# A change to a kernel

A Trainium2 kernel in Tile. Each change is traced through the code before it is run; then its result is given, and at the end why.

## The inputs

From the reference program:

~~~python
D_MODEL = 1024
BATCH = 1
SEQ = 2048
DEPTH = 1
MEM_TOKENS = 256
ROPE_THETA = 10000.0
RMS_EPS = 1e-6
Q_BLOCK = 128
NEG_INF = -1e30
MLA_HEADS = 8
Q_LORA = 256
KV_LORA = 128
MLA_NOPE = 64
MLA_ROPE = 32
MLA_QK = MLA_NOPE + MLA_ROPE
MLA_V = 64
MLA_W = MLA_HEADS * MLA_V
DIFF_HEADS = 4
DIFF_D = 32
DIFF_V = 2 * DIFF_D
DIFF_W = DIFF_HEADS * DIFF_V
MEM_HEADS = 4
MEM_D = 64
MEM_W = MEM_HEADS * MEM_D
D_MIX = MLA_W + DIFF_W + MEM_W
IN_SPLITS = [
    Q_LORA,
    KV_LORA,
    MLA_ROPE,
    DIFF_HEADS * 2 * DIFF_D,
    DIFF_HEADS * 2 * DIFF_D,
    DIFF_W,
    MEM_W,
    D_MIX,
]
D_IN = int(sum(IN_SPLITS))
IN_OFFSETS = [int(v) for v in np.cumsum(IN_SPLITS)[:-1]]
kernel_name = "hymba_mla_diffattn_memory_block"
_drawn_inputs = setup_inputs
def setup_inputs(seed: int = 0) -> dict:
    key = jax.random.key(seed)
    ks = jax.random.split(key, 24)
    f32 = jnp.float32
    def nrm(k, shape, fan_in):
        return jax.random.normal(k, shape, f32) * (fan_in ** -0.5)
    def gain(k, shape):
        return 1.0 + 0.01 * jax.random.normal(k, shape, f32)
    x = jax.random.normal(ks[0], (BATCH, SEQ, D_MODEL), f32)
    mem = jax.random.normal(ks[1], (BATCH, MEM_TOKENS, D_MODEL), f32)
    offsets = jax.random.randint(ks[2], (BATCH, 1), 0, 4096, dtype=jnp.int32)
    positions = offsets + jnp.arange(SEQ, dtype=jnp.int32)[None, :]
    return {
        "x": x,
        "mem": mem,
        "positions": positions,
        "norm_g": gain(ks[3], (DEPTH, D_MODEL)),
        "w_in": nrm(ks[4], (DEPTH, D_MODEL, D_IN), D_MODEL),
        "mla_q_norm_g": gain(ks[5], (DEPTH, Q_LORA)),
        "mla_kv_norm_g": gain(ks[6], (DEPTH, KV_LORA)),
        "w_uq": nrm(ks[7], (DEPTH, Q_LORA, MLA_HEADS * MLA_QK), Q_LORA),
        "w_ukv": nrm(ks[8], (DEPTH, KV_LORA, MLA_HEADS * (MLA_NOPE + MLA_V)), KV_LORA),
        "mla_qn_g": gain(ks[9], (DEPTH, MLA_QK)),
        "mla_kn_g": gain(ks[10], (DEPTH, MLA_QK)),
        "diff_qn_g": gain(ks[11], (DEPTH, DIFF_D)),
        "diff_kn_g": gain(ks[12], (DEPTH, DIFF_D)),
        "diff_lambda": 0.1 * jax.random.normal(ks[13], (DEPTH, 4, DIFF_D), f32),
        "diff_subln_g": gain(ks[14], (DEPTH, DIFF_V)),
        "mem_norm_g": gain(ks[15], (DEPTH, D_MODEL)),
        "w_mem_kv": nrm(ks[16], (DEPTH, D_MODEL, 2 * MEM_W), D_MODEL),
        "mem_qn_g": gain(ks[17], (DEPTH, MEM_D)),
        "mem_kn_g": gain(ks[18], (DEPTH, MEM_D)),
        "w_out": nrm(ks[19], (DEPTH, D_MIX, D_MODEL), D_MIX),
    }
def setup_inputs(seed=0):
    import zlib
    import numpy as np
    out = dict(_drawn_inputs(seed))
    spreads = {}
    factors = {'norm_g': 8.0,
     'mla_q_norm_g': 8.0,
     'mla_kv_norm_g': 8.0,
     'mla_qn_g': 8.0,
     'mla_kn_g': 8.0,
     'diff_qn_g': 8.0,
     'diff_kn_g': 8.0,
     'diff_subln_g': 8.0,
     'mem_norm_g': 8.0,
     'mem_qn_g': 8.0,
     'mem_kn_g': 8.0}
    for name, (base, spread) in spreads.items():
        noise = np.random.default_rng([zlib.crc32(name.encode()), seed]).standard_normal(out[name].shape)
        drawn = base * np.exp(spread * noise) if base else spread * noise
        out[name] = __import__('jax').numpy.asarray(drawn.astype(out[name].dtype))
    for name, factor in factors.items():
        out[name] = (out[name] * factor).astype(out[name].dtype)
    return out
~~~

## The kernel

This version passes the check below. Parts that the changes do not touch are left out, as marked.

~~~python
import math
from contextlib import ExitStack
import numpy as np
import concourse.bass as bass
import concourse.tile as tile
from concourse import mybir
from concourse.masks import make_causal_mask, make_identity, make_lower_triangular
from concourse._compat import with_exitstack
F32 = mybir.dt.float32
F16 = mybir.dt.float16
BF16 = mybir.dt.bfloat16
I32 = mybir.dt.int32
AF = mybir.ActivationFunctionType
ALU = mybir.AluOpType
AX = mybir.AxisListType
P = 128
S = 2048
NT = S // P
NB = 4
DM = 1024
NK = DM // P
EPS = 1e-6
NEG = -1.0e30
WS = 64.0
MS = 32.0
LAM_INIT = 0.8 - 0.6 * math.exp(-0.3 * 0)
def _bc(ap, axis, n):
    ap = ap.unsqueeze(axis)
    shape = list(ap.shape)
    shape[axis] = n
    return ap.broadcast_to(shape)
@with_exitstack
def hybrid_block(ctx: ExitStack, tc: tile.TileContext, x, mem, positions, norm_g, w_in, mla_q_norm_g,
# ... lines 34 to 36 left out
    V, A, G, T, SP = nc.vector, nc.scalar, nc.gpsimd, nc.tensor, nc.sync
    cst = ctx.enter_context(tc.tile_pool(name="cst", bufs=1))
    big = ctx.enter_context(tc.tile_pool(name="big", bufs=22))
    kvp = ctx.enter_context(tc.tile_pool(name="kvp", bufs=5))
    wk = ctx.enter_context(tc.tile_pool(name="wk", bufs=1))
    sm = ctx.enter_context(tc.tile_pool(name="sm", bufs=2))
    dr = ctx.enter_context(tc.tile_pool(name="dr", bufs=1, space=bass.MemoryType.DRAM))
    ps_p = ctx.enter_context(tc.tile_pool(name="ps_p", bufs=2, space=bass.MemoryType.PSUM))
    ps_e = ctx.enter_context(tc.tile_pool(name="ps_e", bufs=3, space=bass.MemoryType.PSUM))
    ps_s = ctx.enter_context(tc.tile_pool(name="ps_s", bufs=2, space=bass.MemoryType.PSUM))
    ps_v = ctx.enter_context(tc.tile_pool(name="ps_v", bufs=1, space=bass.MemoryType.PSUM))
    def stack(shape, name):
        return wk.tile(shape, F16, tag="s2", name=name, bufs=6)
    def bigt(shape, name):
        return big.tile(shape, F16, tag="big", name=name)
    ident = cst.tile([P, P], BF16, name="ident")
    make_identity(nc, ident)
    mask_t = cst.tile([P, P], BF16, name="mask_t")
    make_lower_triangular(nc, mask_t, val=NEG, diag=False)
    mask_e = cst.tile([P, P], BF16, name="mask_e")
    make_causal_mask(nc, mask_e, mask_val=NEG)
    mz = [cst.tile([P, 100], F16, name=f"mz{i}") for i in range(2)]
    for z in mz:
        G.memset(z, 0.0)
    mhalf = cst.tile([P, 1], F32, name="mhalf")
    G.memset(mhalf, -0.5)
    halfpi = cst.tile([P, 1], F32, name="halfpi")
    G.memset(halfpi, math.pi / 2)
    def gain_cols(src, n, name, scale=None, eng=None):
        t = cst.tile([P, n], F32, name=name)
        (eng or SP).dma_start(t, src[0].rearrange("(k p) -> p k", p=P))
        if scale is not None:
            V.tensor_scalar_mul(t, t, scale)
        return t
    def gain_row(src, n, name):
        t = cst.tile([P, n], F32, name=name)
        SP.dma_start(t, src.broadcast_to([P, n]))
        return t
    gx = gain_cols(norm_g, NK, "gx", WS)
    gm = gain_cols(mem_norm_g, NK, "gm", WS, G)
    def rstd_of(ss, shape, name, tag="rstd", eps=EPS):
        r = sm.tile([P, 32 if tag == "rstd" else 8], F32, tag=tag, name=name)
        n = int(np.prod(shape))
        rv = r[:, 0:n]
        if len(shape) == 2:
            rv = rv.rearrange("p (a b) -> p a b", b=shape[1])
        G.tensor_scalar(rv, ss, eps, None, ALU.add)
        m = mhalf
        if len(shape) == 2:
            m = m.unsqueeze(2)
        G.tensor_tensor(rv, rv, m.broadcast_to([P] + list(shape)), ALU.pow)
        return rv
    def stage(name, pool=None):
        if pool is big:
            return big.tile([P, DM], F32, tag="big", name=name)
        if pool is kvp:
            return kvp.tile([P, DM], F32, tag="kT", name=name)
        return wk.tile([P, DM], F32, tag="f4", name=name, bufs=2)
    turned = []
    MPACE = 3
    PACE, NPACE = 6, 6
    def load(dst, src, pace=PACE):
        if 0 < len(turned) < 2 * NPACE:
            with tc.issue_after(turned[max(0, len(turned) - pace)].ins):
                SP.dma_start(dst, src)
        else:
            SP.dma_start(dst, src)
    def fetch_rows(src, name, pool=None, pace=PACE):
        xt = stage(f"xt_{name}", pool)
        load(xt, src, pace)
        return xt
    def turn(dst, src):
        for h in range(2):
            ps = ps_e.tile([P, 512], F32, tag="pe", name="pt")
            for k in range(4):
                T.matmul(ps[:, k * P:k * P + P], lhsT=src[:, (4 * h + k) * P:(4 * h + k + 1) * P], rhs=ident,
                         start=(k == 0), stop=(k == 3), skip_group_check=True)
            d = dst[:, 4 * h:4 * h + 4].rearrange("p k c -> p (k c)")
            last = V.tensor_copy(d, ps) if h else A.activation(d, ps, AF.Copy)
        return last
    def normed_t(xt, name, on_pe=False):
        hi = stack([P, DM], f"xh_{name}")
        ss = sm.tile([P, 1], F32, tag="ss1", name=f"ss_{name}")
        A.activation(hi, xt, AF.Square, scale=1.0 / math.sqrt(DM), accum_out=ss)
        r = rstd_of(ss, [1], f"r_{name}", "rstd_x")
        A.activation(hi, xt, AF.Copy, scale=r)
        ht = bigt([P, 2, NK, P], f"ht_{name}")
        turned.append(turn(ht[:, 0], hi) if on_pe else SP.dma_start_transpose(ht[:, 0], hi))
        lo = stack([P, DM], f"xl_{name}")
        V.scalar_tensor_tensor(lo, xt, r, hi, ALU.mult, ALU.subtract)
        turned.append(turn(ht[:, 1], lo) if on_pe else SP.dma_start_transpose(ht[:, 1], lo))
        return ht
    def load_w(w, cols, gains, name, out, pool=None, ahead=2, pace=PACE):
        n = sum(c for _, c in cols)
        kpu = 2 if n > 256 else 4
        def fetch(i):
            st = stage(f"wst_{name}{i}", pool).rearrange("p (k c) -> p k c", k=2)
            at = 0
            for c0, c in cols:
                load(st[:, :, at:at + c], w[0, 2 * i * P:(2 * i + 2) * P, c0:c0 + c].rearrange("(k p) c -> p k c", p=P), pace)
                at += c
            return st
        sts = [fetch(i) for i in range(ahead - 1)]
        yield 1.0
        for i in range(NK // 2):
            if i + ahead - 1 < NK // 2:
                sts.append(fetch(i + ahead - 1))
                yield 1.0
            st = sts[i]
            if 2 * i % kpu == 0:
                wt = bigt([P, kpu, 2, 1024 // kpu], f"w_{name}{i}")
            for k in range(2):
                g = gains[:, 2 * i + k:2 * i + k + 1]
                dst = wt[:, (2 * i + k) % kpu]
                A.activation(dst[:, 0, :n], st[:, k, :n], AF.Copy, scale=g)
                V.scalar_tensor_tensor(dst[:, 1, :n], st[:, k, :n], g, dst[:, 0, :n], ALU.mult, ALU.subtract)
                out.append(dst)
            yield 1.0
    def project(ps, ht, units, n):
        for k in range(NK):
            wt = units[k]
            T.matmul(ps[:, :n], lhsT=ht[:, 0, k], rhs=wt[:, 0, :n], start=(k == 0), stop=False)
            T.matmul(ps[:, :n], lhsT=ht[:, 0, k], rhs=wt[:, 1, :n], start=False, stop=False)
            T.matmul(ps[:, :n], lhsT=ht[:, 1, k], rhs=wt[:, 0, :n], start=False, stop=(k == NK - 1))
    def project_block(hts, units, n, dst):
        for t in range(4):
            ps = ps_p.tile([P, 512], F32, tag="pp", name="pp")
            project(ps, hts[t], units, n)
            A.activation(dst[:, t, 0:n], ps[:, :n], AF.Copy, scale=1.0 / WS)
            yield 0.01 * n
    def new_qkv(name):
        return wk.tile([P, 4, 256], F32, tag="qkv", name=name, bufs=2)
    def tmp4(name):
        return wk.tile([P, 1024], F32, tag="t4", name=name, bufs=2)
    top = tc.cur_priority
    tc.cur_priority = top + 1000
    g_mk = gain_row(mem_kn_g, 64, "g_mk")
    g_mq = gain_row(mem_qn_g, 64, "g_mq")
    V.tensor_tensor(g_mk, g_mk, g_mq, ALU.mult)
    mk = []
    mv = kvp.tile([P, 2, 4, 130], F16, tag="V", name="mv", bufs=5)
    mem_left = [0]
    def mem_kv():
        units = []
        xts = []
        for t in range(2):
            xts.append(fetch_rows(mem[0, t * P:(t + 1) * P, :], f"m{t}", big, MPACE))
            yield 1.0
        yield from load_w(w_mem_kv, [(0, 512)], gm, "mkv", units, kvp, pace=MPACE)
        hts = []
        for t in range(2):
            hts.append(normed_t(xts[t], f"m{t}"))
            yield 1.0
        kv = tmp4("mem_kv").rearrange("p (t c) -> p t c", t=2)
        for t in range(2):
            ps = ps_p.tile([P, 512], F32, tag="pp", name="pp")
            project(ps, hts[t], units, 512)
            A.activation(kv[:, t, :], ps, AF.Copy, scale=1.0 / WS)
            yield 5.0
        sq = tmp4("mem_sq")[:, 0:512].rearrange("p (t c) -> p t c", t=2)
        A.activation(sq, kv[:, 0:2, 0:256], AF.Square, scale=1.0 / 8.0)
        ss = sm.tile([P, 8], F32, tag="yss", name="mem_ss")
# ... lines 199 to 206 left out
        s2 = stack([P, 8, 128], "mem_s2")
        A.activation(s1, _bc(kn, 2, 2), AF.Copy)
        V.tensor_tensor(s2[:, :, 0:64], kn, s1[:, :, 0, :], ALU.subtract)
        G.memset(s2[:, :, 64:128], MS)
        mk12 = kvp.tile([P, 2, 2, 4, P], F16, tag="kT", name="mk12")
# ... lines 212 to 214 left out
        vv = kv[:, 0:2, 256:512].rearrange("p t (h d) -> p t h d", d=64)
        A.activation(mv[:, :, :, 0:64], vv, AF.Copy)
        V.tensor_tensor(mv[:, :, :, 65:129], vv, mv[:, :, :, 0:64], ALU.subtract)
        G.memset(mv[:, :, :, 64:65], WS)
        mem_left.clear()
        yield 1.0
    cos_t = cst.tile([P, NT, 16], F32, name="cos_t")
    sin_t = cst.tile([P, NT, 16], F32, name="sin_t")
    def rope_tables():
# ... lines 224 to 239 left out
        magic = 12582912.0
        V.tensor_scalar(k, ang, 1.0 / math.pi, magic, ALU.mult, ALU.add)
        V.tensor_scalar_sub(k, k, magic)
        p1 = 201.0 / 64.0
# ... lines 244 to 246 left out
        p3 = math.pi - p1 - p2
        V.scalar_tensor_tensor(r, k, -p1, ang, ALU.mult, ALU.add)
        V.scalar_tensor_tensor(r, k, -p2, r, ALU.mult, ALU.add)
        V.scalar_tensor_tensor(r, k, -p3, r, ALU.mult, ALU.add)
        V.tensor_scalar(h, k, 0.5, -0.25, ALU.mult, ALU.add)
        V.tensor_scalar_add(h, h, magic)
        V.tensor_scalar_sub(h, h, magic)
        V.scalar_tensor_tensor(h, h, -2.0, k, ALU.mult, ALU.add)
        V.tensor_scalar(h, h, -2.0, 1.0, ALU.mult, ALU.add)
        V.scalar_tensor_tensor(w2[:, 0:256], r, -1.0, r, ALU.mult, ALU.max)
        A.activation(w2[:, 256:512], r, AF.Sin)
# ... lines 258 to 264 left out
    g_n = cst.tile([P, 64], F32, name="g_n")
    V.tensor_tensor(g_n, g_q[:, 0:64], g_k[:, 0:64], ALU.mult)
    g_wo = cst.tile([P, 1], F32, name="g_wo")
# ... lines 268 to 274 left out
    lams = cst.tile([P, 2], F32, name="lams")
    neglam = cst.tile([P, 1], F32, name="neglam")
# ... lines 277 to 280 left out
    V.tensor_scalar_sub(neglam, neglam, LAM_INIT)
    tc.cur_priority = top
    def rope_tabs(b, g, name):
        tb = wk.tile([P, 2, 4, 32], F32, tag="rtab", name=f"rt_{name}", bufs=1)
        c = cos_t[:, 4 * b:4 * b + 4, :]
        s = sin_t[:, 4 * b:4 * b + 4, :]
        g1, g2 = _bc(g[:, 0:16], 1, 4), _bc(g[:, 16:32], 1, 4)
        G.tensor_tensor(tb[:, 0, :, 0:16], c, g1, ALU.mult)
        G.tensor_tensor(tb[:, 0, :, 16:32], c, g2, ALU.mult)
        G.tensor_tensor(tb[:, 1, :, 0:16], s, g2, ALU.mult)
        G.tensor_tensor(tb[:, 1, :, 16:32], s, g1, ALU.mult)
        return tb
    def rope(dst, src, tb, nh, eng, name):
        tmp = tmp4(f"rtmp_{name}")[:, 0:128 * nh].rearrange("p (t h d) -> p t h d", t=4, d=32)
        C = _bc(tb[:, 0], 2, nh)
        Sn = _bc(tb[:, 1], 2, nh)
        eng.tensor_tensor(dst, src, C, ALU.mult)
        eng.tensor_tensor(tmp[..., 0:16], src[..., 16:32], Sn[..., 0:16], ALU.mult)
        eng.tensor_tensor(tmp[..., 16:32], src[..., 0:16], Sn[..., 16:32], ALU.mult)
        eng.tensor_tensor(dst[..., 0:16], dst[..., 0:16], tmp[..., 0:16], ALU.subtract)
        eng.tensor_tensor(dst[..., 16:32], dst[..., 16:32], tmp[..., 16:32], ALU.add)
    def rope_in_place(q, tb, nh, eng, tmp):
        tmp = tmp.rearrange("p (t h d) -> p t h d", t=4, d=32)
        C = _bc(tb[:, 0], 2, nh)
        Sn = _bc(tb[:, 1], 2, nh)
        eng.tensor_tensor(tmp[..., 0:16], q[..., 16:32], Sn[..., 0:16], ALU.mult)
        eng.tensor_tensor(tmp[..., 16:32], q[..., 0:16], Sn[..., 16:32], ALU.mult)
        eng.tensor_tensor(q, q, C, ALU.mult)
        eng.tensor_tensor(q[..., 0:16], q[..., 0:16], tmp[..., 0:16], ALU.subtract)
        eng.tensor_tensor(q[..., 16:32], q[..., 16:32], tmp[..., 16:32], ALU.add)
    zsc = dr.tile([3, P, NT, 2 * P], F32, name="zsc")
    part = dr.tile([P, NT, DM], F32, name="part")
    ysc = dr.tile([P, NB, 8, 1024], F16, name="ysc")
    hts = []
    def put_v(vt, ps):
        A.activation(vt[:, :, 0:64], ps, AF.Copy, scale=1.0 / WS)
        V.scalar_tensor_tensor(vt[:, :, 65:129], ps, 1.0 / WS, vt[:, :, 0:64], ALU.mult, ALU.subtract)
    def put_gate(z, ps):
        A.activation(z, ps, AF.Tanh, scale=0.5 / WS)
        V.scalar_tensor_tensor(z, z, 1.0, ps, ALU.add, ALU.mult)
    def new_qb(shape, name):
        return wk.tile(shape, F16, tag="qB", name=name, bufs=5)
    ready = set()
    EB = 1
    RP = 400
    class Step:
        pass
    def est_block(st, i, nmap, mrow, lhs, rhs):
        b = st.b
        mx = sm.tile([P, nmap, 4, 2], F32, tag="mx", name=f"mx{i}_{st.name}", bufs=2)
        fold = b >= EB
        for m in range(nmap):
            for t in range(4):
                if fold and t % 2 == 0:
                    er = wk.tile([P, 2, 512], BF16, tag="er", name="er", bufs=1)
                for c in range(b + 1):
                    ps = ps_e.tile([P, 512], F32, tag="pe", name="pe")
                    n = (4 if c < b else t + 1) * P
                    T.matmul(ps[:, 0:n], lhsT=lhs(m, t), rhs=rhs(m, c, n // P), start=True, stop=c < b)
                    if c == b:
                        T.matmul(ps[:, t * P:n], lhsT=ident, rhs=mask_e, start=False, stop=True)
                    if not fold:
                        V.reduce_max(mx[:, m, t, c:c + 1], ps[:, 0:n], axis=AX.X)
                    elif c == 0:
                        A.activation(er[:, t % 2], ps, AF.Copy)
                    else:
                        ec = wk.tile([P, 512], BF16, tag="ec", name="ec", bufs=4)
                        A.activation(ec[:, 0:n], ps[:, 0:n], AF.Copy)
                        V.tensor_tensor(er[:, t % 2, 0:n], er[:, t % 2, 0:n], ec[:, 0:n], ALU.max)
                    yield 0.5
                if fold and t % 2:
                    for n in (256, 128, 64):
                        V.tensor_tensor(er[:, :, 0:n], er[:, :, 0:n], er[:, :, n:2 * n], ALU.max)
                    V.reduce_max(mx[:, m, t - 1:t + 1, 0], er[:, :, 0:64], axis=AX.X)
            z = mz[0]
            mz.reverse()
            tc.cur_priority -= RP
            V.tensor_scalar_mul(z[:, 96:100], mx[:, m, :, 0], -1.0 / MS)
            ps = ps_e.tile([P, 512], F32, tag="pe", name="pr")
            for t in range(4):
                T.matmul(ps[0:97, t * P:t * P + P], lhsT=z[:, t:t + 97], rhs=ident, start=(t == 0), stop=(t == 3),
                         skip_group_check=True)
            A.activation(mrow(m), ps[96:97, :].rearrange("p (t k) -> p t k", k=P), AF.Copy)
            tc.cur_priority += RP
            yield 0.0
    def prep_d(st, units):
        g, b, nm = st.g, st.b, st.name
        qk = new_qkv(f"qkv_{nm}")[:, :, 0:256]
        vt = kvp.tile([P, 4, 2, 130], F16, tag="V", name=f"V_{nm}", bufs=5)
        st.z = wk.tile([P, 4, P], F32, tag="zt", name=f"zt_{nm}", bufs=3)
        G.memset(vt[:, :, :, 64:65], 1.0)
        for t in range(4):
            ps = ps_p.tile([P, 512], F32, tag="pp", name="pp")
            project(ps, hts[4 * b + t], units, 512)
            A.activation(qk[:, t], ps[:, 0:256], AF.Copy, scale=1.0 / WS)
            put_v(vt[:, t], ps[:, 256:384].rearrange("p (h d) -> p h d", d=64))
            put_gate(st.z[:, t], ps[:, 384:512])
            yield 5.1
        sq = tmp4(f"sq_{nm}")
        A.activation(sq.rearrange("p (t c) -> p t c", t=4), qk, AF.Square, scale=1.0 / math.sqrt(32))
        yield 1.0
        ss = sm.tile([P, 32], F32, tag="ss", name=f"ss_{nm}")
        V.reduce_sum(ss, sq.rearrange("p (a d) -> p a d", d=32), axis=AX.X)
        yield 1.0
        for w, gain in ((1, g_dk), (0, g_dq)):
            r4 = qk[:, :, 128 * w:128 * w + 128].rearrange("p t (m d) -> p t m d", d=32)
            rope_in_place(r4, rope_tabs(b, gain, f"{nm}{w}"), 4, V, sq[:, 512 * w:512 * w + 512])
            if w:
                r = rstd_of(ss, [32], f"r_{nm}").rearrange("p (t m) -> p t m", m=8)
            yield 2.0
        yield 1.0
        yield 1.0
        yield 1.0
        kT = kvp.tile([P, 2, 4, 2, P], F16, tag="kT", name=f"kT_{nm}")
        st.qs, st.qB = [], []
        for w in (1, 0):
            r3 = qk[:, :, 128 * w:128 * w + 128]
            r4 = r3.rearrange("p t (m d) -> p t m d", d=32)
            V.tensor_tensor(r4, r4, _bc(r[:, :, 4 * w:4 * w + 4], 3, 32), ALU.mult)
            yield 1.0
            for i in range(2):
                dst = stack([P, 4, 2, 4, 32], f"s{w}{i}_{nm}")
                src = r4[:, :, 2 * i:2 * i + 2, :]
                G.memset(dst[:, :, :, 3, :], MS if w else 0.0)
                at_hi, at_lo = ((0, 2), 1) if w else ((0, 1), 2)
                for k in at_hi:
                    A.activation(dst[:, :, :, k, :], src, AF.Copy)
                V.tensor_tensor(dst[:, :, :, at_lo, :], src, dst[:, :, :, 0, :], ALU.subtract)
                if w:
                    out = kT[:, i].rearrange("p t m k -> p (t m) k")
                else:
                    qB = new_qb([P, 4, 2, P], f"qB{i}_{nm}")
                    st.qB.append(qB)
                    out = qB.rearrange("p t m k -> p (t m) k")
                SP.dma_start_transpose(out, dst.rearrange("p t m r d -> p (t m r d)"))
                yield 1.0
        st.kTs = st.prev.kTs + [kT] if st.b else [kT]
        st.Vs = st.prev.Vs + [vt] if st.b else [vt]
        yield 1.0
        yield 1.0
        for i in range(2):
            yield from est_block(st, i, 2, lambda m: st.qB[i][96:97, :, m, :], lambda m, t: st.qB[i][0:96, t, m, :],
                                 lambda m, c, n: st.kTs[c][0:96, i, 0:n, m, :])
            ready.add((st.name, i))
            yield 1.0
    class Map:
        def __init__(self, scale, scores, vtile, njt, diag0, unit, done):
            self.scale, self.scores, self.vtile, self.njt, self.diag0 = scale, scores, vtile, njt, diag0
            self.unit, self.done = unit, done
        def cost(self, j):
            return self.unit * (4 - max(0, j - self.diag0)) / 4
        def head(self, j):
            t0 = max(0, j - self.diag0)
            n = (4 - t0) * P
            ps = ps_s.tile([P, 512], F32, tag="st", name="st")
            self.scores(ps, j, t0, n, j >= self.diag0)
            p32 = wk.tile([P, 512], F32, tag="p32", name="p32", bufs=4)
            plo = wk.tile([P, 512], F16, tag="plo", name="plo", bufs=4)
            phi = p32.bitcast(BF16).rearrange("p (n t) -> p n t", t=2)[:, :, 1]
            A.activation(p32[:, :n], ps[:, :n], AF.Exp, scale=self.scale)
            V.tensor_tensor(plo[:, :n], p32[:, :n], phi[:, :n], ALU.subtract)
            return t0, phi, plo
        def tail(self, j, t0, phi, plo):
            if j == 0:
                self.pv = ps_v.tile([P, 4, P], F32, tag="pv", name="pv")
            pvv, vt = self.pv, self.vtile(j)
            for t in range(t0, 4):
                c = slice((t - t0) * P, (t - t0 + 1) * P)
                T.matmul(pvv[:, t, 0:65], lhsT=phi[:, c], rhs=vt[:, 0:65], start=(j == 0 and t == 0), stop=False,
                         skip_group_check=True)
                T.matmul(pvv[:, t, 0:64], lhsT=phi[:, c], rhs=vt[:, 65:129], start=False, stop=False, skip_group_check=True)
            if self.late is not None:
                self.low(*self.late)
            self.late = (j, t0, plo)
            if j < self.njt - 1:
                return None
            self.low(*self.late)
            rl = sm.tile([P, 4], F32, tag="rl", name="rl", bufs=4)
            V.reciprocal(rl, pvv[:, :, 64])
            return self.done(pvv[:, :, 0:64], rl)
        late = None
        def low(self, j, t0, plo):
            pvv, vt = self.pv, self.vtile(j)
            for t in range(t0, 4):
                c = slice((t - t0) * P, (t - t0 + 1) * P)
                last["pv"] = T.matmul(pvv[:, t, 0:65], lhsT=plo[:, c], rhs=vt[:, 0:65], start=False,
                                      stop=(j == self.njt - 1), skip_group_check=True)
    def new_ys(ct, b):
        return wk.tile([P, 2, 4, P], F16, tag="ys", name=f"ys{ct}_{b}", bufs=1)
    def finish(st, y, ct, ys, keep=False):
        b = st.b
        A.activation(ys[:, 0], y, AF.Copy)
        yield 1.0
        V.tensor_tensor(ys[:, 1], y, ys[:, 0], ALU.subtract)
        yt = wk.tile([P, 2, 4, P], F16, tag="yt", name=f"yt{ct}_{b}", bufs=1)
# ... lines 476 to 478 left out
        else:
            SP.dma_start(ysc[:, b, ct, :], yt.rearrange("p h t k -> p (h t k)"))
            stored.add((b, ct))
        yield 1.0
    last = {}
    stored = set()
    def await_y(b, cs):
        while any((b, c) not in stored for c in cs):
            yield 0.5
    def maps_d(st):
        b = st.b
        y = wk.tile([P, 4, 2, 64], F32, tag="y", name=f"y_{st.name}", bufs=2)
        maps = []
        for m in range(4):
            h = m // 2
            def scores(ps, j, t0, n, diag, m=m, h=h):
                T.matmul(ps[:, :n], lhsT=st.kTs[j // 4][0:97, h, j % 4, m % 2, :], rhs=st.qB[h][0:97, t0:4, m % 2, :],
                         start=True, stop=not diag)
                if diag:
                    T.matmul(ps[:, 0:P], lhsT=ident, rhs=mask_t, start=False, stop=True)
            def done(o, rl, m=m, h=h):
                if m % 2 == 0:
                    V.tensor_tensor(y[:, :, h, :], o, _bc(rl, 2, 64), ALU.mult)
                    return None
                V.tensor_scalar_mul(rl, rl, neglam)
                for t in range(4):
                    V.scalar_tensor_tensor(y[:, t, h, :], o[:, t, :], rl[:, t:t + 1], y[:, t, h, :], ALU.mult, ALU.add)
                return post_d(st, y) if m == 3 else None
            maps.append(Map(1.0 / math.sqrt(32), scores, lambda j, h=h: st.Vs[j // 4][:, j % 4, h, :], 4 * b + 4, 4 * b,
                            0.6, done))
        return maps
    def post_d(st, y):
        y8 = y.rearrange("p t h d -> p (t h) d")
        ss = sm.tile([P, 8], F32, tag="yss", name=f"yss_{st.name}")
# ... lines 513 to 526 left out
    def prep_m(st, units):
        b, nm = st.b, st.name
        qkv = new_qkv(f"qkv_{nm}")[:, :, 0:256]
        for t in range(4):
            ps = ps_p.tile([P, 512], F32, tag="pp", name="pp")
            project(ps, hts[4 * b + t], units, 512)
            A.activation(qkv[:, t], ps[:, 0:256], AF.Copy, scale=1.0 / WS)
            zt = wk.tile([P, 256], F32, tag="zc", name=f"zc2{b}{t}", bufs=2)
# ... lines 535 to 539 left out
        A.activation(sq, qkv, AF.Square, scale=1.0 / 8.0)
        yield 1.0
        ss = sm.tile([P, 32], F32, tag="ss", name=f"ss_{nm}")
# ... lines 543 to 551 left out
        st.qA = kvp.tile([P, 2, 4, 2, P], F16, tag="kT", name=f"qA_{nm}")
        st.qs, st.qB = [], []
# ... lines 554 to 562 left out
    def est_m(st):
        b, nm = st.b, st.name
# ... lines 565 to 568 left out
        mx = sm.tile([P, 2, 4, 2], F32, tag="mx", name=f"mx_{nm}", bufs=2)
        for i in range(2):
            for t in range(4):
                ps = ps_e.tile([P, 512], F32, tag="pe", name="pe")
# ... lines 573 to 582 left out
    def maps_m(st):
        maps = []
        ys = {}
        st.z = []
        for i in range(2):
            z = wk.tile([P, 4, P], F32, tag="zt", name=f"zt_{st.name}{i}", bufs=3)
            SP.dma_start(z, zsc[2, :, 4 * st.b:4 * st.b + 4, P * i:P * i + P])
            st.z.append(z)
        for h in range(4):
            def scores(ps, j, t0, n, diag, h=h):
                T.matmul(ps, lhsT=mk[0][:, j, h, :], rhs=st.qA[:, h // 2, :, h % 2, :], start=True, stop=False)
                T.matmul(ps, lhsT=mk[1][:, j, h, :], rhs=st.qB[h // 2][:, :, h % 2, :], start=False, stop=True)
            def done(o, rl, h=h):
                hp, i = h // 2, h % 2
                if i == 0:
                    ys[hp] = wk.tile([P, 4, 2, 64], F32, tag="y", name=f"y_{st.name}{hp}", bufs=2)
                V.tensor_tensor(ys[hp][:, :, i, :], o, _bc(rl, 2, 64), ALU.mult)
                return post_y(st, ys[hp], st.z[hp], 6 + hp) if i else None
            maps.append(Map(1.0 / 8.0, scores, lambda j, h=h: mv[:, j, h, :], 2, 2, 0.8, done))
        return maps
    def post_y(st, y, z, ct):
        yf = y.rearrange("p t h d -> p t (h d)")
        V.tensor_tensor(yf, yf, z, ALU.mult)
        yield 1.0
        yield from finish(st, yf, ct, new_ys(ct, st.b), keep=st.name == steps[-1].name)
    def gates(b, chunk, units):
        for t in range(4):
            ps = ps_p.tile([P, 512], F32, tag="pp", name="pp")
            project(ps, hts[4 * b + t], units, 256)
            zt = wk.tile([P, 256], F32, tag="zc", name=f"zc{chunk}{b}{t}", bufs=2)
            A.activation(zt, ps[:, 0:256], AF.Tanh, scale=0.5 / WS)
            V.scalar_tensor_tensor(zt, zt, 1.0, ps[:, 0:256], ALU.add, ALU.mult)
            SP.dma_start(zsc[chunk, :, 4 * b + t, :], zt)
            yield 2.6
# ... lines 617 to 619 left out
    lkv_d = dr.tile([P, NB, 1024], F16, name="lkv_d")
    lq_d = dr.tile([P, NB, 2048], F16, name="lq_d")
    def f16_tmp(name):
        return tmp4(name).bitcast(F16)
    def kv_latents():
        units = []
        yield from load_w(w_in, [(256, 160)], gx, "lk", units)
        for b in range(NB):
# ... lines 628 to 633 left out
            ss = sm.tile([P, 4], F32, tag="ssl", name=f"sslk{b}")
            sk = cst.tile([P, 4], F32, name=f"sskr{b}")
# ... lines 636 to 640 left out
            kr = cst.tile([P, 4, 32], F32, name=f"krot{b}")
# ... lines 642 to 646 left out
            s2 = stack([P, 4, 2, 128], f"lk{b}")
            A.activation(s2[:, :, 0, :], kl[:, :, 0:128], AF.Copy)
            V.tensor_tensor(s2[:, :, 1, :], kl[:, :, 0:128], s2[:, :, 0, :], ALU.subtract)
            lt = f16_tmp(f"lkt{b}")[:, 0:1024]
# ... lines 651 to 656 left out
    def q_latents():
        units = []
        yield from load_w(w_in, [(0, 256)], gx, "lq", units)
        for b in range(NB):
            ql = new_qkv(f"ql{b}")[:, :, 0:256]
            yield from project_block(hts[4 * b:4 * b + 4], units, 256, ql)
            sq = tmp4(f"lsq{b}").rearrange("p (t c) -> p t c", t=4)
            A.activation(sq, ql, AF.Square, scale=1.0 / 16.0)
            yield 1.0
            ss = sm.tile([P, 4], F32, tag="ssl", name=f"sslq{b}")
# ... lines 667 to 673 left out
            for i in range(2):
                s1 = stack([P, 2, 2, 256], f"lq{i}{b}")
                src = ql[:, 2 * i:2 * i + 2]
                A.activation(s1[:, :, 0, :], src, AF.Copy)
                V.tensor_tensor(s1[:, :, 1, :], src, s1[:, :, 0, :], ALU.subtract)
                SP.dma_start_transpose(lt[:, 8 * i:8 * i + 8], s1.rearrange("p t h c -> p (t h c)"))
                yield 0.5
            SP.dma_start(lq_d[:, b, :], lt.rearrange("p a k -> p (a k)"))
        lat_left.remove(1)
    wuq, wukv = [], []
    lat_q, lat_kv = [], []
    def load_a_weights():
        while lat_left:
            yield 0.5
        for i in range(2):
            lk = bigt([P, 2, 4, 2, P], f"latk{i}")
            SP.dma_start(lk.rearrange("p b t h k -> p b (t h k)"), lkv_d[:, 2 * i:2 * i + 2, :])
            lat_kv.append(lk)
        for b in range(NB):
            lq = bigt([P, 4, 2, 2, P], f"latq{b}")
# ... lines 694 to 698 left out
        for src, rows, n, gains, dst, name in ((w_uq, 2, 768, gq, wuq, "uq"), (w_ukv, 1, 1024, gkv, wukv, "ukv")):
            for c in range(rows):
                f = wk.tile([P, 1024], F32, tag="f4", name=f"f_{name}{c}", bufs=2)
                SP.dma_start(f[:, :n], src[0, c * P:(c + 1) * P, :])
                yield 1.0
                wt = bigt([P, 2, 1024], f"w_{name}{c}")
                gcol = gains[:, c:c + 1]
                if dst is wuq:
                    A.activation(wt[:, 0, :n], f[:, :n], AF.Copy, scale=gcol)
                    V.scalar_tensor_tensor(wt[:, 1, :n], f[:, :n], gcol, wt[:, 0, :n], ALU.mult, ALU.subtract)
                else:
                    fs = f.rearrange("p (g h w d) -> p g w h d", h=2, w=2, d=64)
                    ws = wt.rearrange("p x (g w h d) -> p x g w h d", h=2, w=2, d=64)
                    for k in range(2):
                        A.activation(ws[:, 0, :, k], fs[:, :, k], AF.Copy, scale=gcol)
                        V.scalar_tensor_tensor(ws[:, 1, :, k], fs[:, :, k], gcol, ws[:, 0, :, k], ALU.mult, ALU.subtract)
                dst.append(wt)
                yield 1.0
    AB = [int(c) for c in str(13)]
    def new_v(b, nm):
        if b in AB:
            return bigt([P, 4, 2, 130], f"V_{nm}")
        return kvp.tile([P, 4, 2, 130], F16, tag="V", name=f"V_{nm}", bufs=5)
    def prep_a(st):
        g, b, nm = st.g, st.b, st.name
# ... lines 724 to 727 left out
        vt = new_v(b, nm)
        G.memset(vt[:, :, :, 64:65], WS)
        for t in range(4):
            ps = ps_p.tile([P, 512], F32, tag="pp", name="pp")
            q0, k0 = 192 * g, 256 * g
            first = True
            for c in range(2):
                for hx, hw in ((0, 0), (0, 1), (1, 0)):
                    T.matmul(ps[:, 0:192], lhsT=lat_q[b][:, t, hx, c, :], rhs=wuq[c][:, hw, q0:q0 + 192], start=first,
                             stop=False, skip_group_check=True)
                    first = False
            for i, (hx, hw) in enumerate(((0, 0), (0, 1), (1, 0))):
                T.matmul(ps[:, 192:448], lhsT=lat_kv[b // 2][:, b % 2, t, hx, :], rhs=wukv[0][:, hw, k0:k0 + 256],
                         start=False, stop=(i == 2), skip_group_check=True)
            A.activation(q[:, t], ps[:, 0:192].rearrange("p (h d) -> p h d", d=96), AF.Copy, scale=1.0 / WS)
            A.activation(kn[:, t, :, 0:64], ps[:, 192:320].rearrange("p (h d) -> p h d", d=64), AF.Copy, scale=1.0 / WS)
            put_v(vt[:, t], ps[:, 320:448].rearrange("p (h d) -> p h d", d=64))
            yield 1.6
        sqt = tmp4(f"sqq_{nm}")
        sq = sqt[:, 0:768].rearrange("p (t h d) -> p t h d", t=4, d=96)
        ss = sm.tile([P, 2, 8], F32, tag="ssa", name=f"ss_{nm}")
        for i, m in enumerate((sqt, knt)):
            sk = m[:, 768:1024].rearrange("p (t h d) -> p t h d", t=2, d=64)
            A.activation(sk, kn[:, 2 * i:2 * i + 2, :, 0:64], AF.Square, scale=1.0 / math.sqrt(96))
            V.reduce_sum(ss[:, 1, 4 * i:4 * i + 4], sk.rearrange("p t h d -> p (t h) d"), axis=AX.X)
        A.activation(sq, q, AF.Square, scale=1.0 / math.sqrt(96))
# ... lines 754 to 758 left out
        s4 = ss[:, 1, :].rearrange("p (t h) -> p t h", h=2)
        G.tensor_tensor(s4, s4, _bc(ss_kr[b], 2, 2), ALU.add)
        r = rstd_of(ss.rearrange("p a b -> p (a b)"), [16], f"r_{nm}")
        rq = r[:, 0:8].rearrange("p (t h) -> p t h", h=2)
# ... lines 763 to 771 left out
        kT = bigt([P, 2, 4, 2, P], f"kT_{nm}") if b in AB else kvp.tile([P, 2, 4, 2, P], F16, tag="kT", name=f"kT_{nm}")
        st.qs, st.qB = [], []
        for h in range(2):
            ks = stack([P, 4, 2, P], f"ks{h}_{nm}")
            A.activation(ks[:, :, 0, 0:96], kn[:, :, h], AF.Copy)
            lo = V.tensor_tensor(ks[:, :, 1, 0:96], kn[:, :, h], ks[:, :, 0, 0:96], ALU.subtract)
            with tc.issue_after(lo.ins):
                V.memset(ks[:, :, :, 96:128], MS)
            SP.dma_start_transpose(kT[:, h].rearrange("p t l k -> p (t l) k"), ks.rearrange("p t l d -> p (t l d)"))
            yield 1.0
            qs = stack([P, 2, 4, P], f"qs{h}_{nm}")
            A.activation(qs[:, 0, :, 0:96], q[:, :, h], AF.Copy)
            lo = V.tensor_tensor(qs[:, 1, :, 0:96], q[:, :, h], qs[:, 0, :, 0:96], ALU.subtract)
            with tc.issue_after(lo.ins):
                V.memset(qs[:, :, :, 96:128], 0.0)
            st.qB.append(new_qb([P, 2, 4, P], f"qB{h}_{nm}"))
            SP.dma_start_transpose(st.qB[h].rearrange("p l t k -> p (l t) k"), qs.rearrange("p l t d -> p (l t d)"))
            yield 1.0
        st.kTs = st.prev.kTs + [kT] if b else [kT]
        st.Vs = st.prev.Vs + [vt] if b else [vt]
        yield 1.0
        yield 1.0
        for h in range(2):
            yield from est_block(st, h, 1, lambda m: st.qB[h][96:97, 0, :, :], lambda m, t: st.qB[h][0:96, 0, t, :],
                                 lambda m, c, n: st.kTs[c][0:96, h, 0:n, 0, :])
            ready.add((nm, h))
            yield 1.0
    def maps_a(st):
        b = st.b
        g = st.g
        assert g // 2 not in z_left
        st.z = wk.tile([P, 4, P], F32, tag="zt", name=f"zt_{st.name}", bufs=3)
        SP.dma_start(st.z, zsc[g // 2, :, 4 * b:4 * b + 4, P * (g % 2):P * (g % 2) + P])
        y = wk.tile([P, 4, 2, 64], F32, tag="y", name=f"y_{st.name}", bufs=2)
        maps = []
        for h in range(2):
            def scores(ps, j, t0, n, diag, h=h):
                kt = st.kTs[j // 4]
                q = st.qB[h]
                T.matmul(ps[:, :n], lhsT=kt[0:97, h, j % 4, 0, :], rhs=q[0:97, 0, t0:4, :], start=True, stop=False)
                T.matmul(ps[:, :n], lhsT=kt[0:96, h, j % 4, 0, :], rhs=q[0:96, 1, t0:4, :], start=False, stop=False)
                T.matmul(ps[:, :n], lhsT=kt[0:96, h, j % 4, 1, :], rhs=q[0:96, 0, t0:4, :], start=False, stop=not diag)
                if diag:
                    T.matmul(ps[:, 0:P], lhsT=ident, rhs=mask_t, start=False, stop=True)
            def done(o, rl, h=h):
                V.tensor_tensor(y[:, :, h, :], o, _bc(rl, 2, 64), ALU.mult)
                return post_y(st, y, st.z, st.g) if h else None
            maps.append(Map(1.0 / math.sqrt(96), scores, lambda j, h=h: st.Vs[j // 4][:, j % 4, h, :], 4 * b + 4, 4 * b,
                            1.0, done))
        return maps
    wout = {}
    def load_wout(cs):
        for c in cs:
            f = wk.tile([P, 1024], F32, tag="f4", name=f"f_wo{c}", bufs=2)
            SP.dma_start(f, w_out[0, c * P:(c + 1) * P, :])
            yield 1.0
            wt = bigt([P, 2, 1024], f"wo{c}")
            s = g_wo if c in (4, 5) else WS
            A.activation(wt[:, 0, :], f, AF.Copy, scale=s)
            V.scalar_tensor_tensor(wt[:, 1, :], f, s, wt[:, 0, :], ALU.mult, ALU.subtract)
            wout[c] = wt
            yield 1.0
    def y_pair(b, c):
        yt = bigt([P, 2, 2, 512], f"yl{b}{c}")
        SP.dma_start(yt.rearrange("p c h k -> p (c h k)"), ysc[:, b, c:c + 2, :].rearrange("p c n -> p (c n)"))
        return yt
    def out_tile(yt, t, hf, acc):
        ps = ps_p.tile([P, 512], F32, tag="pp", name="pp")
        tk = slice(P * t, P * t + P)
        o = slice(512 * hf, 512 * hf + 512)
        n = len(yt)
        for i, (c, y) in enumerate(yt):
            T.matmul(ps, lhsT=y[:, 0, tk], rhs=wout[c][:, 0, o], start=(i == 0), stop=False)
            T.matmul(ps, lhsT=y[:, 0, tk], rhs=wout[c][:, 1, o], start=False, stop=False)
            T.matmul(ps, lhsT=y[:, 1, tk], rhs=wout[c][:, 0, o], start=False, stop=(i == n - 1))
        V.scalar_tensor_tensor(acc, ps, 0.5 / WS, acc, ALU.mult, ALU.add)
    def out_dm():
        yield from load_wout(range(4, 8))
        for b in range(NB):
            yield from await_y(b, range(4, 8))
            yts = [y_pair(b, 4), y_pair(b, 6)]
            yt = [(4 + i, yts[i // 2][:, i % 2]) for i in range(4)]
            for t in range(4):
                i = 4 * b + t
                xr = wk.tile([P, DM], F32, tag="f4", name=f"xr{i}", bufs=2)
# ... lines 857 to 861 left out
                SP.dma_start(part[:, i, :], xr)
        yield from load_wout(range(0, 4))
    def out_a(b):
        yield from await_y(b, range(0, 4))
        yts = [y_pair(b, 0), y_pair(b, 2)]
        yt = [(i, yts[i // 2][:, i % 2]) for i in range(4)]
        for t in range(4):
            i = 4 * b + t
            xr = wk.tile([P, DM], F32, tag="f4", name=f"xa{i}", bufs=2)
# ... lines 871 to 876 left out
    HELD = 4
    def out_last():
        b = NB - 1
        yield from await_y(b, range(0, 3))
        y01 = y_pair(b, 0)
        y2 = bigt([P, 2, 2, 512], "yl_last")
# ... lines 883 to 885 left out
        for t in range(4):
            acc = big.tile([P, DM], F32, tag="big", name=f"acc{t}")
# ... lines 888 to 913 left out
    units = {"m": [], "d": []}
    started = []
    def d_prep(st):
        if st.b == 0 and st.g:
            units["d"] = []
            yield from load_w(w_in, d_cols[st.g], gx, f"d{st.g}", units["d"])
        while len(units["d"]) < NK:
            yield 0.5
        yield from prep_d(st, units["d"])
    def d_feed():
        rope_tables()
        yield from load_w(w_in, d_cols[0], gx, "d0", units["d"])
    def x_feed():
        while not started:
            yield 0.5
        xt = fetch_rows(x[0, 4 * P:5 * P, :], "x4")
        for i in range(4, NT):
            nx = fetch_rows(x[0, P * i + P:P * i + 2 * P, :], f"x{i + 1}") if i + 1 < NT else None
            hts.append(normed_t(xt, f"x{i}"))
            xt = nx
            yield 1.0
    def m_prep(st):
        b = st.b
        if b == 0:
            def row(i):
                xts.append(fetch_rows(x[0, P * i:P * i + P, :], f"x{i}", big))
            def norm(i):
                hts.append(normed_t(xts[i], f"x{i}", True))
# ... lines 942 to 967 left out
    def a_prep(st):
        if st.g == 0 and st.b == 0:
            yield from load_a_weights()
        yield from prep_a(st)
    def z_feed(chunk):
        zu = []
        yield from load_w(w_in, [z_cols[chunk]], gx, f"z{chunk}", zu)
        for b in range(NB):
            yield from gates(b, chunk, zu)
        z_left.remove(chunk)
    steps = []
# ... lines 979 to 996 left out
    for st in steps:
# ... lines 998 to 1000 left out
    class Task:
        def __init__(self, gen, total, lo, hi, knee=None):
            self.gen, self.cum = gen, 0.0
            self.points = [(0.0, lo), knee or (0.0, lo), (total, hi)]
        def key(self):
            i = 1 if self.cum >= self.points[1][0] else 0
            (c0, p0), (c1, p1) = self.points[i:i + 2]
            return p0 + (p1 - p0) * min(1.0, (self.cum - c0) / (c1 - c0))
        def advance(self):
            try:
                self.cum += next(self.gen)
                return True
            except StopIteration:
                return False
    LEAD = 11.0
    POST = 8.0
    START = -60.0
    prep_q, lo = [], START
    for st in steps:
# ... lines 1020 to 1039 left out
    def unit_list():
        for st in steps:
            while (st.name, 0) not in ready:
                yield None
            c = 0.0
            maps = st.maps(st)
            for k, mp in enumerate(maps):
                while (st.name, 2 * k // len(maps)) not in ready:
                    yield None
                for j in range(mp.njt):
                    yield st, mp, j, at[st.name] + c
                    c += mp.cost(j)
    FP = 150
    QP = 200
    EP = 200
    DEPTH = 2
    ulist = unit_list()
    heads, posts = [], []
    def more_heads():
        while len(heads) < DEPTH:
            u = next(ulist, None)
            if u is None:
                return
            st, mp, j, p0 = u
            heads.append((mp, j, p0, mp.head(j)))
# ... lines 1065 to 1102 left out
_INS = ['x', 'mem', 'positions', 'norm_g', 'w_in', 'mla_q_norm_g', 'mla_kv_norm_g', 'w_uq', 'w_ukv', 'mla_qn_g',
        'mla_kn_g', 'diff_qn_g', 'diff_kn_g', 'diff_lambda', 'diff_subln_g', 'mem_norm_g', 'w_mem_kv', 'mem_qn_g',
        'mem_kn_g', 'w_out']
def kernel(**inputs):
# ... lines 1107 to 1110 left out
    for name in _INS:
        a = np.ascontiguousarray(inputs[name])
        arrays[f"in_{name}_dram"] = a
        args.append(nc.dram_tensor(f"in_{name}_dram", a.shape, mybir.dt.from_np(a.dtype), kind="ExternalInput").ap())
    args.append(nc.dram_tensor("out_0_dram", (1, S, DM), F32, kind="ExternalOutput").ap())
# ... lines 1116 to 1120 left out
~~~

## The check

Each version is built for the chip and then run in the instruction-level simulator with its race detector on. The run must end, and the outputs must be finite and agree with the reference within bounds. A version can fail by a data race, a semaphore race, a deadlock, NaN or inf, wrong values, a read of memory that it has not written, or a refusal by the build. The simulator fills memory that was never written with NaN and refuses most reads of bytes that still belong to an earlier tile. Tile gives a tile its slot at its first write; tiles of one tag take their slots in the order in which the code first writes them, while other ready work may be reordered; a deadlock over slots is found when the kernel is built.

## Change 1, to the kernel above

~~~diff
--- before.py
+++ after.py
@@ -4,7 +4,7 @@
 import concourse.bass as bass
 import concourse.tile as tile
 from concourse import mybir
-from concourse.masks import make_causal_mask, make_identity, make_lower_triangular
+from concourse.masks import make_identity, make_lower_triangular
 from concourse._compat import with_exitstack
 F32 = mybir.dt.float32
 F16 = mybir.dt.float16
@@ -53,9 +53,7 @@
     make_identity(nc, ident)
     mask_t = cst.tile([P, P], BF16, name="mask_t")
     make_lower_triangular(nc, mask_t, val=NEG, diag=False)
-    mask_e = cst.tile([P, P], BF16, name="mask_e")
-    make_causal_mask(nc, mask_e, mask_val=NEG)
-    mz = [cst.tile([P, 100], F16, name=f"mz{i}") for i in range(2)]
+    mz = [cst.tile([P, 100], F16, name=f"mz{i}") for i in range(3)]
     for z in mz:
         G.memset(z, 0.0)
     mhalf = cst.tile([P, 1], F32, name="mhalf")
@@ -157,7 +155,8 @@
             wt = units[k]
             T.matmul(ps[:, :n], lhsT=ht[:, 0, k], rhs=wt[:, 0, :n], start=(k == 0), stop=False)
             T.matmul(ps[:, :n], lhsT=ht[:, 0, k], rhs=wt[:, 1, :n], start=False, stop=False)
-            T.matmul(ps[:, :n], lhsT=ht[:, 1, k], rhs=wt[:, 0, :n], start=False, stop=(k == NK - 1))
+            mm = T.matmul(ps[:, :n], lhsT=ht[:, 1, k], rhs=wt[:, 0, :n], start=False, stop=(k == NK - 1))
+        return mm
     def project_block(hts, units, n, dst):
         for t in range(4):
             ps = ps_p.tile([P, 512], F32, tag="pp", name="pp")
@@ -322,7 +321,14 @@
         return wk.tile(shape, F16, tag="qB", name=name, bufs=5)
     ready = set()
     EB = 1
-    RP = 400
+    pending = []
+    def flush(after):
+        if after is None:
+            while pending:
+                pending.pop(0)()
+        elif pending:
+            with tc.issue_after(after.ins):
+                flush(None)
     class Step:
         pass
     def est_block(st, i, nmap, mrow, lhs, rhs):
@@ -336,9 +342,11 @@
                 for c in range(b + 1):
                     ps = ps_e.tile([P, 512], F32, tag="pe", name="pe")
                     n = (4 if c < b else t + 1) * P
-                    T.matmul(ps[:, 0:n], lhsT=lhs(m, t), rhs=rhs(m, c, n // P), start=True, stop=c < b)
+                    mm = T.matmul(ps[:, 0:n], lhsT=lhs(m, t), rhs=rhs(m, c, n // P), start=True, stop=c < b)
                     if c == b:
-                        T.matmul(ps[:, t * P:n], lhsT=ident, rhs=mask_e, start=False, stop=True)
+                        mm = T.matmul(ps[:, t * P:n], lhsT=mask_t, rhs=ident, start=False, stop=True)
+                    if t == 2 and c == 0:
+                        flush(mm)
                     if not fold:
                         V.reduce_max(mx[:, m, t, c:c + 1], ps[:, 0:n], axis=AX.X)
                     elif c == 0:
@@ -353,16 +361,20 @@
                         V.tensor_tensor(er[:, :, 0:n], er[:, :, 0:n], er[:, :, n:2 * n], ALU.max)
                     V.reduce_max(mx[:, m, t - 1:t + 1, 0], er[:, :, 0:64], axis=AX.X)
             z = mz[0]
-            mz.reverse()
-            tc.cur_priority -= RP
+            mz.append(mz.pop(0))
             V.tensor_scalar_mul(z[:, 96:100], mx[:, m, :, 0], -1.0 / MS)
-            ps = ps_e.tile([P, 512], F32, tag="pe", name="pr")
-            for t in range(4):
-                T.matmul(ps[0:97, t * P:t * P + P], lhsT=z[:, t:t + 97], rhs=ident, start=(t == 0), stop=(t == 3),
-                         skip_group_check=True)
-            A.activation(mrow(m), ps[96:97, :].rearrange("p (t k) -> p t k", k=P), AF.Copy)
-            tc.cur_priority += RP
-            yield 0.0
+            def row(z=z, m=m):
+                ps = ps_e.tile([P, 512], F32, tag="pe", name="pr")
+                for t in range(4):
+                    T.matmul(ps[0:97, t * P:t * P + P], lhsT=z[:, t:t + 97], rhs=ident, start=(t == 0), stop=(t == 3),
+                             skip_group_check=True)
+                A.activation(mrow(m), ps[96:97, :].rearrange("p (t k) -> p t k", k=P), AF.Copy)
+                if m == nmap - 1:
+                    ready.add((st.name, i))
+            pending.append(row)
+            if st.name == steps[-1].name:
+                yield 0.5
+                flush(None)
     def prep_d(st, units):
         g, b, nm = st.g, st.b, st.name
         qk = new_qkv(f"qkv_{nm}")[:, :, 0:256]
@@ -371,7 +383,7 @@
         G.memset(vt[:, :, :, 64:65], 1.0)
         for t in range(4):
             ps = ps_p.tile([P, 512], F32, tag="pp", name="pp")
-            project(ps, hts[4 * b + t], units, 512)
+            flush(project(ps, hts[4 * b + t], units, 512))
             A.activation(qk[:, t], ps[:, 0:256], AF.Copy, scale=1.0 / WS)
             put_v(vt[:, t], ps[:, 256:384].rearrange("p (h d) -> p h d", d=64))
             put_gate(st.z[:, t], ps[:, 384:512])
@@ -421,7 +433,6 @@
         for i in range(2):
             yield from est_block(st, i, 2, lambda m: st.qB[i][96:97, :, m, :], lambda m, t: st.qB[i][0:96, t, m, :],
                                  lambda m, c, n: st.kTs[c][0:96, i, 0:n, m, :])
-            ready.add((st.name, i))
             yield 1.0
     class Map:
         def __init__(self, scale, scores, vtile, njt, diag0, unit, done):
@@ -737,8 +748,9 @@
                              stop=False, skip_group_check=True)
                     first = False
             for i, (hx, hw) in enumerate(((0, 0), (0, 1), (1, 0))):
-                T.matmul(ps[:, 192:448], lhsT=lat_kv[b // 2][:, b % 2, t, hx, :], rhs=wukv[0][:, hw, k0:k0 + 256],
-                         start=False, stop=(i == 2), skip_group_check=True)
+                mm = T.matmul(ps[:, 192:448], lhsT=lat_kv[b // 2][:, b % 2, t, hx, :], rhs=wukv[0][:, hw, k0:k0 + 256],
+                              start=False, stop=(i == 2), skip_group_check=True)
+            flush(mm)
             A.activation(q[:, t], ps[:, 0:192].rearrange("p (h d) -> p h d", d=96), AF.Copy, scale=1.0 / WS)
             A.activation(kn[:, t, :, 0:64], ps[:, 192:320].rearrange("p (h d) -> p h d", d=64), AF.Copy, scale=1.0 / WS)
             put_v(vt[:, t], ps[:, 320:448].rearrange("p (h d) -> p h d", d=64))
@@ -794,7 +806,6 @@
         for h in range(2):
             yield from est_block(st, h, 1, lambda m: st.qB[h][96:97, 0, :, :], lambda m, t: st.qB[h][0:96, 0, t, :],
                                  lambda m, c, n: st.kTs[c][0:96, h, 0:n, 0, :])
-            ready.add((nm, h))
             yield 1.0
     def maps_a(st):
         b = st.b
~~~

### Trace

1. The hunks in order.
- The import of `make_causal_mask` and the tile `mask_e` go. `mz` grows from 2 to 3 tiles `[P, 100]` F16 in `cst`.
- `project` returns its last matmul.
- `RP` goes. `pending` and `flush(after)` come; `flush` traces deferred closures under `tc.issue_after(after.ins)`.
- `est_block`: the diagonal mask matmul becomes `lhsT=mask_t, rhs=ident`, and `flush(mm)` runs at `t == 2 and c == 0`.
- `est_block`: `mz` rotates three ways. The `pr` matmuls (tag `pe`, pool `ps_e`, 3 slots), the copy into `mrow(m)` and `ready.add` move into the closure `row(z, m)`. The last step flushes at once.
- `prep_d` and `prep_a` flush after each projection and lose their own `ready.add`.

2. Is `mask_e` or `RP` still used? In the printed lines both appear only where the diff removes them. `maps_m` has no mask matmul. Lines 573 to 582 of `est_m` are left out, so its use of `mz` or `RP` cannot be traced.

3. Is the new mask the right way round? A matmul gives `lhsT.T @ rhs`, so the new line adds `mask_t.T`. In `scores`, `lhsT=kt`, `rhs=q` put keys on partitions, and `lhsT=ident, rhs=mask_t` adds `mask_t[k, q]`: NEG strictly below the diagonal, k > q. In `est_block`, `lhsT=lhs(m, t)` puts queries on partitions, so the added `[q, k]` entry is `mask_t[k, q]`, NEG for k > q. That is causal, with the diagonal kept. Both operands are BF16 128×128 in SBUF and the output `ps[:, t*P:n]` is 128 columns of the same bank. Each sum is one product NEG×1 plus zeros, finite in fp32. `make_lower_triangular` writes `mask_t` before any read.

4. What does `row` capture? `z` and `m` are bound by default arguments. `mrow`, `i`, `st` and `nmap` are parameters of that `est_block` call and stay fixed. But `mrow` is itself a lambda from the caller, `lambda m: st.qB[i][96:97, :, m, :]` in `prep_d` and `lambda m: st.qB[h][96:97, 0, :, :]` in `prep_a`. It reads the caller's loop variable when it is called, not when it is made. In the passing code it was called inside the same loop trip. Now it is called at a later flush. Does the loop variable still hold the same value then?

5. `prep_a` by hand, for a step that is not the last, `nmap = 1`.
- h = 0: the `t` loop runs; the flush at t = 2, c = 0 drains older rows. `z[:, 96:100]` gets `-mx/MS` for head 0, and `row(z, 0)` is appended. No `yield` follows `pending.append(row)`; `est_block` returns, and `prep_a` does `yield 1.0` with h still 0.
- On resumption h becomes 1 and the second `est_block` begins. At t = 2, c = 0 `flush(mm)` runs head 0's `row`. `mrow(0)` now evaluates `st.qB[1][96:97, 0, :, :]`. Head 0's maxima go into head 1's row 96, and `ready.add((st.name, 0))` follows, since the parameter `i` is 0.
- Head 1's `row` is flushed later, with h = 1 for good, and overwrites `qB[1]` row 96 with the right values. `ready` for head 1 comes only after this, so head 1 is sound.
- `qB[0]` row 96 never gets its maximum.

6. Could another flush fall in that single `yield 1.0`? The other flush sites are in `prep_d`, `prep_a` and `est_block` of other steps. The queueing of `prep_q` (lines 1020 to 1039) is left out. Even with overlapping preparations, a flush would have to land in that one gap for every step but the last. Nothing printed forces that.

7. `prep_d`, `nmap = 2`. With i = 0, m = 0's row is flushed at m = 1, t = 2, c = 0, while i is still 0: correct. Row m = 1 of i = 0 is flushed inside the call with i = 1 and writes `qB[1][96:97, :, 1, :]`. So `qB[0]` map 1 loses its shift. Rows of i = 1 resolve to `qB[1]` and land last, overwriting the stray values. The last step is exempt, because `flush(None)` runs after `yield 0.5` within the same call.

8. What does the unwritten row hold? In `prep_a`, `V.memset(qs[:, :, :, 96:128], 0.0)` precedes the transpose into `st.qB[h]`. In `prep_d`, `G.memset(dst[:, :, :, 3, :], MS if w else 0.0)` zeroes columns 96 to 127 for q, and the transpose fills all of `qB`. Row 96 is therefore written, with zeros. The read `q[0:97, 0, t0:4, :]` meets no stale or unwritten bytes. The term `MS × row96` is 0, so `A.activation(p32..., AF.Exp, scale=self.scale)` sees raw scores.

9. How large are raw scores? The gains are scaled by 8, so normed q and k entries are about 8 in size. MLA: the dot product over 96 has deviation 64×√96, and the scale 1/√96 leaves about 64. Diff: 64×√32/√32, again about 64. Exp in fp32 overflows above about 88.7, which is 1.4 deviations, about 8 % of unmasked scores. One 128×128 tile holds hundreds of those, so `p32` gets inf. `plo = p32 - phi` is then inf − inf = NaN. Earlier still, `plo` is F16 and its value, about `p32`/256, exceeds 65504 once a score passes about 17. NaN flows through `pvv`, `rl` and `y` into the output.

10. Remaining places.
- `mz` reuse: at most one row is pending when the next `z` is written, because each map flushes at t = 2 before its own `tensor_scalar_mul`. Three tiles cover that, and the PE read is traced before the tile comes round again.
- `pe` slots: at the flush, `ps` is written but its reader is traced after `pr`. Two live tiles of 3, and the copy out of `pr` needs only the `pr` matmuls, which precede later `pe` writes on PE. No slot cycle forms.
- In `prep_d` and `prep_a` the flush sits between the projection and the copies out of `pp`. It touches `pe` and the earlier step's `qB`, a different bank.
- `qB` has 5 slots and 2 per step; each late write comes before its own half's `ready`, hence before any score read of that half.
- Trace stall: a pending row waits for the next flush. The last step's flushes drain all. The driver, lines 1065 to 1102, is left out.
- Space: `mask_e` frees 256 bytes per partition and `mz` adds 224.

11. Weighing. The mask swap is exact, and slots, banks and space close on the printed lines. The late binding of `h` and `i` in `mrow` is fixed at trace time, so it holds on every schedule once one step resumes without an intervening flush. It leaves zeros, not unwritten bytes, so no read refusal comes first. Softmax without a shift would be harmless for small scores, but the ×8 gains put many scores past 88.7. The forecast is inf from the Exp and NaN in the output. A build failure or stall from the left-out `est_m` or driver lines ranks well below.

Verdict before the run: it produces NaN or inf (chance of passing: 6 in 100).

### Result

The version produced NaN or inf.

~~~text
NonfiniteError: dt.float32@st_3085_set:[[512, 128], [1, 512]]_acted has 4824 nonfinite elements, 7.36083984375%
~~~

## Trying a fix

Steps 5 and 7 found this: `row` calls `mrow(m)` after the caller's `h` or `i` has advanced. The message's 4824 nonfinite elements, 7.36083984375%, fit one 128×512 activation output, as with `p32`. Evaluating `mrow(m)` when `row` is defined fixes both callers.

~~~diff
--- before.py
+++ after.py
@@ -364,10 +364,10 @@
             mz.append(mz.pop(0))
             V.tensor_scalar_mul(z[:, 96:100], mx[:, m, :, 0], -1.0 / MS)
-            def row(z=z, m=m):
+            def row(z=z, m=m, dst=mrow(m)):
                 ps = ps_e.tile([P, 512], F32, tag="pe", name="pr")
                 for t in range(4):
                     T.matmul(ps[0:97, t * P:t * P + P], lhsT=z[:, t:t + 97], rhs=ident, start=(t == 0), stop=(t == 3),
                              skip_group_check=True)
-                A.activation(mrow(m), ps[96:97, :].rearrange("p (t k) -> p t k", k=P), AF.Copy)
+                A.activation(dst, ps[96:97, :].rearrange("p (t k) -> p t k", k=P), AF.Copy)
                 if m == nmap - 1:
                     ready.add((st.name, i))
~~~

The destination is now fixed in the loop trip that made the row, so every `qB` row 96 gets its own shift before `ready` admits its scores. No tile, matmul or flush is added, and the failing version already built. The remaining risk is the left-out body of `est_m`: if it takes tiles from `mz` in another order, it could overwrite a pending `z`. That weighs less than the repaired binding, so a pass is forecast. Chance of passing: 87 in 100.

The patched version passed the check.

The run confirms that fixing `dst` at definition cures the fault in `prep_d` and `prep_a`; the patched version was not run on a chip. It adds no ordering and gives up no part of the change. The forecast's "every `qB` row 96" reaches too far: `est_block` serves those two callers, while the `qB` of an `m` step is handled in left-out lines. The concern about `est_m` guessed at such lines. No further printed place needs mending.

## Why change 1 failed

The deciding rule is Python's, not the chip's: a lambda reads the loop variable of its enclosing function when it is called, not when it is made. The original kernel called `mrow(m)` inside the same loop trip, which protected both callers before the change. A chip would be harmed too, since the wrong slice is traced into the program and the unshifted exponentials exceed fp32 (not run).

The trace in hindsight. Steps 4, 5 and 7 decided it; step 8 showed zeros rather than unwritten bytes, and step 9 the overflow.

Step 9's "about 8 %" is in keeping with the reported share. The run stopped at a nonfinite activation result, so the path through `plo`, `pvv` and `y` was not observed.

Steps 2, 6 and 10 rested on left-out lines. The runs settle that `est_m` raised no missing name, that the driver did not stall, and that stray flushes did not cover every gap of step 6. The patched version keeps the mask swap, the three `mz` tiles and the flush sites that steps 3 and 10 cleared. No second fault showed.

To carry over. When a change defers traced work into a closure that runs later, check every callable it invokes, including lambdas passed in by callers, for variables of an enclosing function, such as a loop variable, that are read at call time and may be rebound before it. Then check what the missed destination holds and whether the inputs tolerate that value.
